# A change to a kernel

A Trainium2 kernel in raw Bass. Each change is traced through the code before it is run; then its result is given, and at the end why.

## The inputs

From the reference program:

~~~python
D_MODEL = 1024
BATCH = 1
SEQ = 512
DEPTH = 2
EPS = 1e-6
ROPE_THETA = 10000.0
NEG = -1e30
TINY = 1e-30
Q_BLOCK = 128
NSA_HEADS = 8
NSA_KV_GROUPS = 2
NSA_HEAD_DIM = 64
CMP_BLOCK = 32
CMP_STRIDE = 16
CMP_HIDDEN = 4 * NSA_HEAD_DIM
SLC_BLOCK = 64
SLC_TOPK = 16
N_LOCAL_FORCED = 2
FORCE_BONUS = 1e4
SLC_Q_BLOCK = 64
WINDOW = 512
MLA_HEADS = 8
MLA_Q_LORA = 256
MLA_KV_LORA = 128
MLA_NOPE = 64
MLA_ROPE = 32
MLA_V = 64
D_FF = 4 * D_MODEL
NSA_Q_COLS = NSA_HEADS * NSA_HEAD_DIM
NSA_KV_COLS = 2 * NSA_KV_GROUPS * NSA_HEAD_DIM
NSA_GATE_COLS = 3 * NSA_HEADS
IN_SPLITS = (NSA_Q_COLS, NSA_KV_COLS, NSA_KV_COLS, NSA_KV_COLS, NSA_GATE_COLS,
             MLA_Q_LORA, MLA_KV_LORA, MLA_ROPE, D_MODEL, D_MODEL)
IN_COLS = sum(IN_SPLITS)
kernel_name = 'hybrid_nsa_mla_gated_block'
_gather_bg = jax.vmap(jax.vmap(lambda t, i: t[i]))
_drawn_inputs = setup_inputs
def setup_inputs(seed: int = 0) -> dict:
    key = jax.random.key(seed)
    ks = jax.random.split(key, 20)
    L = DEPTH
    hd = NSA_HEAD_DIM
    def nrm(k, shape, scale):
        return jax.random.normal(k, shape, jnp.float32) * scale
    def gain(k, shape):
        return 1.0 + nrm(k, shape, 0.02)
    return {
        'x': nrm(ks[0], (BATCH, SEQ, D_MODEL), 1.0),
        'attn_norm': gain(ks[1], (L, D_MODEL)),
        'w_in': nrm(ks[2], (L, D_MODEL, IN_COLS), D_MODEL ** -0.5),
        'cmp_pe': nrm(ks[3], (L, 2, CMP_BLOCK, hd), 0.1),
        'cmp_w1': nrm(ks[4], (L, 2, CMP_BLOCK * hd, CMP_HIDDEN), (CMP_BLOCK * hd) ** -0.5),
        'cmp_w2': nrm(ks[5], (L, 2, CMP_HIDDEN, hd), CMP_HIDDEN ** -0.5),
        'nsa_w_o': nrm(ks[6], (L, NSA_Q_COLS, D_MODEL), NSA_Q_COLS ** -0.5),
        'mla_q_norm': gain(ks[7], (L, MLA_Q_LORA)),
        'mla_kv_norm': gain(ks[8], (L, MLA_KV_LORA)),
        'mla_w_uq': nrm(ks[9], (L, MLA_Q_LORA, MLA_HEADS * (MLA_NOPE + MLA_ROPE)), MLA_Q_LORA ** -0.5),
        'mla_w_ukv': nrm(ks[10], (L, MLA_KV_LORA, MLA_HEADS * (MLA_NOPE + MLA_V)), MLA_KV_LORA ** -0.5),
        'mla_w_o': nrm(ks[11], (L, MLA_HEADS * MLA_V, D_MODEL), (MLA_HEADS * MLA_V) ** -0.5),
        'w_out': nrm(ks[12], (L, D_MODEL, D_MODEL), D_MODEL ** -0.5),
        'mlp_norm': gain(ks[13], (L, D_MODEL)),
        'w_up': nrm(ks[14], (L, D_MODEL, D_FF), D_MODEL ** -0.5),
        'w_down': nrm(ks[15], (L, D_FF, D_MODEL), D_FF ** -0.5),
        'final_norm': gain(ks[16], (D_MODEL,)),
    }
def setup_inputs(seed=0):
    import zlib
    import numpy as np
    out = dict(_drawn_inputs(seed))
    spreads = {}
    factors = {'attn_norm': 8.0,
     'cmp_pe': 2.711,
     'mla_q_norm': 8.0,
     'mla_kv_norm': 8.0,
     'final_norm': 2.846}
    for name, (base, spread) in spreads.items():
        noise = np.random.default_rng([zlib.crc32(name.encode()), seed]).standard_normal(out[name].shape)
        drawn = base * np.exp(spread * noise) if base else spread * noise
        out[name] = jnp.asarray(drawn.astype(out[name].dtype))
    for name, factor in factors.items():
        out[name] = (out[name] * factor).astype(out[name].dtype)
    return out
~~~

## The kernel

This version passes the check below. Parts that the changes do not touch are left out, as marked.

~~~python
from contextlib import ExitStack
import concourse.bass as bass
from concourse import mybir
F32 = mybir.dt.float32
R32 = mybir.dt.float32r
BF16 = mybir.dt.bfloat16
ACT = mybir.ActivationFunctionType
ALU = mybir.AluOpType
AX = mybir.AxisListType
P = 128
L = 2
S = 512
D = 1024
KT = D // P
QT = S // P
HD = 64
HEADS = 8
PAIRS = HEADS // 2
N_CMP = (S - 32) // 16 + 1
NC = 32
# ... lines 21 to 46 left out
SMALL_AT = {("Q", 1): [0], ("CQ", 1): [1], ("CQ", 2): [2], ("Q", 2): [3], ("MISC", 0): [4], ("Q", 3): [5],
            ("GATE", 1): [7], ("GATE", 2): [8], ("GATE", 3): [9]}
def earlier(u):
    if u in SN:
        return SMALL[SN[u] - 2] if SN[u] >= 2 else -1
    return BIG[BN[u] - 2] if BN[u] >= 2 else BN[u] - 2
WUSED0 = 2
NSA_JOBS = [(t, e, br, qt) for t in range(PAIRS) for e in range(2) for br in range(2) for qt in reversed(range(QT))]
MLA_JOBS = [(t, e, 0, qt) for t in range(PAIRS) for e in range(2) for qt in reversed(range(QT))]
JOBS = NSA_JOBS + MLA_JOBS
NJ, NSA_NJ = len(JOBS), len(NSA_JOBS)
NHP = NJ // QT
# ... lines 59 to 67 stand in the diff
FILL[12].append((("WT", 1), 0))
for n in range(len(DURING) * PIECES):
    at = max(n - 1, 0) if n < PIECES else n - 1 + n // PIECES if n < 3 * PIECES else 14 + (n - 3 * PIECES) * 6 // 5
    FILL[at].append((DURING[n // PIECES], n % PIECES))
for item, steps in ((("MLA", 1), (65, 66, 67, 71)), (("MLA", 2), (73, 74, 75, 78)), (("WA", 0), (76, 77, 79, 80)),
                    (("MLA", 3), (81, 82, 83, 86)), (("WA", 1), (84, 85, 87, 88)), (("WA", 2), (90, 91, 93, 94)),
                    (("WA", 3), (96, 97, 98, 99))):
    for piece, i in enumerate(steps):
        FILL[i].append((item, piece))
FIRST_STEP = {item: min(i for i in FILL if (item, 0) in FILL[i]) for item in DURING + LATE}
LAST_STEP = {item: max(i for i in FILL if any(item == x for x, _ in FILL[i])) for item in DURING + LATE}
SPLIT_STEP = {}
# ... lines 80 to 106 left out
for t in (("HT", 1), ("W2V", 0), ("WT", 0), ("WT", 1)):
    BANK[t] = 5
shared = [t for _, t in ENDED if t[0] != "WT"]
# ... lines 110 to 147 left out
def build(nc, units, units_n, params, x_in, tables, cf32, cmasks, gates_dram, out):
    ctx = ExitStack()
    with ctx:
# ... lines 151 to 156 left out
        x = sb("x", [P, KT, S], F32)
        stage = sb("stage", [P, 2, 1024], F32)
        wsplit = sb("wsplit", [P, 2, 2, 1024], R32)
        xg = sb("xg", [P, 2, KT, S], R32)
        area = sb("area", [P, AREA], R32)
        area_b = sb("area_b", [P, 2 * 2 * PT_LEN], R32)
        with nc.sbuf_tensor("csq", [P, 3, S], F32) as csq:
            pass
        pcT = sb("pcT", [P, 2, 2, S], R32)
# ... lines 166 to 168 left out
        cn = sb("cn", [P, 2, 3, S], R32)
        on = sb("on", [P, 2, 3, S], R32)
        vblk = sb("vblk", [P, 2, 4, P], R32)
        F = sb("F", [P, 8, S], F32)
        E = sb("E", [P, 6, S], F32)
        Y = sb("Y", [P, 2, S], F32)
        rs = sb("rs", [P, S], F32)
        kpe = sb("kpe", [P, S], F32)
        rope = sb("rope", [P, 3, S], F32)
# ... lines 178 to 190 left out
        QS = area[:, 0:4096].rearrange("p (h n) -> p h n", h=HEADS)
# ... lines 192 to 201 left out
        kcmp = area_b[:, S + PT_STEP:S + PT_STEP + 4 * NC].rearrange("p (c n) -> p c n", c=2)
        HV = area_b[:, 4352:5376].rearrange("p (c j g n) -> p c j g n", c=2, j=2, g=2)
        ident, mask01 = constf[:, 0, :], constf[:, 1, :].rearrange("p (q n) -> p q n", q=QT)
# ... lines 205 to 210 left out
        TP = [bank("T0"), bank("T1")]
        O = [bank("O0"), bank("O1")]
        PS = G + TP + O
# ... lines 214 to 216 left out
        tbf = E[:, 3:5, :].rearrange("p a n -> p (a n)")
        half_out = [E[:, 4, :], E[:, 5, :], Y[:, 0, :], Y[:, 1, :], rs[:, :], kpe[:, :], E[:, 0, :], E[:, 1, :]]
# ... lines 219 to 239 left out
        def g_tile(t):
            return PS[BANK[t]]
        def last_tile(n):
            return PS[LAST_BANKS[n % 4]]
        def b_tile(m):
            return (SB + TP)[m % 4]
        def pt_view(slot, c, qt):
            if qt < 3:
                t = PT[:, slot, c, 0:QT * PT_STEP].rearrange("p (k n) -> p k n", n=PT_STEP)
                return t[:, 0:qt + 1, qt * P:(qt + 1) * P]
            t = PT[:, slot, c, P:P + QT * PT_STEP].rearrange("p (k n) -> p k n", n=PT_STEP)
            return t[:, 0:QT, 2 * P:3 * P]
        def tp_view(i, qt):
            return TP[i][:, 0:(qt + 1) * P].rearrange("p (k n) -> p k n", n=P)
        def closes(j):
            t, e, br, qt = JOBS[j]
            if qt > 0 or (j < NSA_NJ and br == 0):
                return None
            return (0 if j < NSA_NJ else HEADS) + 2 * t + e
        def o_place(n, c):
# ... lines 260 to 266 stand in the diff
        s_w = sems("s_w0", "s_w1")
        s_wn = sems("s_wn0", "s_wn1")
        s_whi, s_whin = sems("s_whi", "s_whin")
        s_wlon = sems("s_wlon0", "s_wlon1")
        s_wlo = sems("s_wlo0", "s_wlo1")
        s_wused = sem("s_wused")
        s_first = sem("s_first")
        s_gfree = sem("s_gfree")
        s_par = sem("s_par")
        s_sq, s_sqadd = sems("s_sq", "s_sqadd")
        s_ms, s_rms, s_rec, s_diag, s_spread, s_rs = sems("s_ms", "s_rms", "s_rec", "s_diag", "s_spread", "s_rs")
        s_tab = sem("s_tab")
# ... lines 279 to 294 left out
        s_cs, s_cmax, s_cexp, s_cw = sems("s_cs", "s_cmax", "s_cexp", "s_cw")
# ... lines 296 to 343 left out
        def _(pool):
# ... lines 345 to 351 left out
            with pool.Fori(0, L) as l:
                def key_rest(br):
                    pool.wait_ge(s_rhi, l * 6 + (br + 1))
                    for gr in range(2):
                        src = F[64 * gr:64 * gr + 64, 4 + (br + 1) % 2, :]
                        for hf in range(2):
                            ins = pool.tensor_tensor(KN[64 * hf:64 * hf + 64, br, gr, 1, :], src,
                                                     KN[64 * gr:64 * gr + 64, br, gr, 0, :], ALU.subtract)
                    ins.then_inc(s_kl, 1)
                def scale(j):
                    pool.wait_ge(s_rsum, l * (NJ // 2) + (j // 2 + 1))
                    pool.sem_inc(s_stand, 1)
                    t, e, br, qt = JOBS[j]
                    p, col = prob(j, (qt + 1) * P), (1 + br) * HEADS + 2 * t + e
                    pool.tensor_scalar(p, p, rsum[:, j % 8:j % 8 + 1], gt[:, qt, col:col + 1] if j < NSA_NJ else 1.0,
                                       ALU.mult, ALU.mult).then_inc(s_scl, 1)
                def split_lo(u):
                    split_rounded(pool, l, u)
                    pool.tensor_tensor(wslot(u)[:, 1, :], staged(u), wslot(u)[:, 0, :], ALU.subtract)\
                        .then_inc(s_wlo[BN[u] % 2], 1)
                def store_gate(i):
                    pool.wait_ge(s_ty, l * NGATE + (i + 1))
                    pool.sem_inc(s_stand, 1)
                    pool.dma_start(gates_dram[i], Y[:, i % 2, :]).then_inc(s_gst[i % 2], 16)
                def output_rest(n, scaled):
# ... lines 377 to 383 stand in the diff
                    u = max(v for v in SPLIT_STEP if SPLIT_STEP[v] <= FIRST_STEP["MLA", p])
                    split_done(pool, l, u)
                    pool.wait_ge(s_mhi, l * NMHI + (MHI["PE", p] + 1))
                    pool.tensor_tensor(MK[64:128, p % 2, :, 1, :], kpe[64:128, :].unsqueeze(1).broadcast_to([64, 2, S]),
                                       MK[64:128, p % 2, :, 0, :], ALU.subtract).then_inc(s_mlo, 1)
                    pool.wait_ge(s_mlo, l * NMLO + (MLO["PE", p] + 1))
                def mla_query_rest(p, e):
                    pool.wait_ge(s_mhi, l * NMHI + (MHI["MQ", p, e] + 1))
                    pool.tensor_tensor(MQ[:, p % 2, e, 1, :], E[:, e, :], MQ[:, p % 2, e, 0, :], ALU.subtract)\
                        .then_inc(s_mlo, 1)
                def load_gate(m):
                    pool.wait_ge(s_gst[m % 2], l * (16 * KT) + 16 * (m // 2 + 1))
# ... lines 396 to 400 left out
                    pool.dma_start(E[:, 2 + m % 2, :], gates_dram[m]).then_inc(s_ald[m % 2], 16)
                for br in range(2):
                    key_rest(br)
                for i in range(FIRST_GATE):
                    store_gate(i)
                for i in range(STEPS):
                    if i % 2 == 0 and 0 <= i - LAG_SUM < NJ:
                        scale(i - LAG_SUM)
                        scale(i - LAG_SUM + 1)
                    for u in SPLIT_STEP:
                        if SPLIT_STEP[u] == i - 1:
                            split_lo(u)
                    j = i - LAG_O - 2
                    if 0 <= j < NJ and closes(j) is not None:
# ... lines 415 to 421 stand in the diff
                    for m in range(KT):
                        if EMPTY["A", m] == i + 4:
                            load_gate(m)
                    for t in EMPTY_AT[i - 2]:
                        if t[0] == "GATE":
                            store_gate(t[1])
                        if t[0] == "MQ":
                            mla_query_rest(t[1], t[2])
                for y in range(2):
                    pool.wait_ge(s_gst[y], (l + 1) * (16 * KT))
                def load_late_gate(m):
                    if m < 4:
                        pool.wait_ge(s_plo, l * NJ + NJ)
# ... lines 435 to 440 left out
                for m in range(KT):
# ... lines 442 to 446 left out
                    pool.tensor_tensor(H[:, 1, m, :], F[:, 6 + m % 2, :], H[:, 0, m, :], ALU.subtract).then_inc(s_mglo, 1)
# ... lines 448 to 455 left out
        def _(act):
            def split_hi(l, u, f=0):
                split_begins(act, l, u, f)
                act.activation(wslot(u)[:, 0, :], staged(u), ACT.Copy).then_inc(s_whin if u in SN else s_whi, 1)
            def square(n, m, x_ready, gain):
# ... lines 461 to 464 left out
                act.activation(xg[:, 0, m, :], x[:, m, :], ACT.Copy, scale=gain).then_inc(s_xhi, 1)
# ... lines 466 to 468 left out
            def spread(n):
                act.wait_ge(s_spread, n + 1)
                act.activation(rs[:, :], SB[0][:, :], ACT.Copy).then_inc(s_rs, 1)
# ... lines 472 to 480 left out
            with act.Fori(0, L) as l:
                def emptied(t):
                    act.wait_ge(s_gfree, l * NG + (TILE[t] + 1 + GFREE0))
                def swap(r):
# ... lines 485 to 487 left out
                    for q in range(4):
                        o = q ^ 1
                        ins = act.activation(F[32 * q:32 * q + 32, r % 2, :], g_tile(ROPED[r])[32 * o:32 * o + 32, :], ACT.Copy)
                    ins.then_inc(s_rot, 1)
                def q_hi(t):
                    act.wait_ge(s_roped, l * 7 + (t + 4))
                    q = F[:, 4 + (t + 3) % 2, :]
                    act.activation(QS[0:64, 2 * t, :], q[0:64], ACT.Copy, scale=NSA_SCALE)
                    act.activation(QS[64:128, 2 * t + 1, :], q[64:128], ACT.Copy, scale=NSA_SCALE).then_inc(s_rhi, 1)
                def k_hi(br):
                    act.wait_ge(s_roped, l * 7 + (2 + br))
                    for gr in range(2):
                        k = F[64 * gr:64 * gr + 64, 4 + (br + 1) % 2, :]
                        for hf in range(2):
                            ins = act.activation(KN[64 * hf:64 * hf + 64, br, gr, 0, :], k, ACT.Copy)
                    ins.then_inc(s_rhi, 1)
                def v_hi():
                    act.wait_ge(s_rs, l * 2 + 1)
                    act.wait_ge(s_wused, l * NU + (UNIT["V", 1] + 1 + WUSED0))
                    for tt in range(QT):
                        src = SB[tt // 2][:, 256 * (tt % 2):256 * (tt % 2) + 256].rearrange("p (a n) -> p a n", n=HD)
                        dst = VN[:, tt, :, :, 0:HD].rearrange("p b g n -> p (b g) n")
                        ins = act.activation(dst, src, ACT.Copy, scale=rc[:, 0, tt:tt + 1])
                    ins.then_inc(s_vhi, 1)
                def copies(kind):
# ... lines 513 to 515 left out
                    else:
                        emptied(("VC", 0))
                        act.wait_ge(s_tb, l * 2 + 1)
                        src = E[:, 0, :]
                    for gr in range(2):
                        act.activation(E[0:64, 1 + gr, :], src[64 * gr:64 * gr + 64, :], ACT.Copy)
                        ins = act.activation(E[64:128, 1 + gr, 0:S - 1], src[64 * gr:64 * gr + 64, 1:S], ACT.Copy)
                    ins.then_inc(s_cc, 1)
                def blocks_hi(kind):
                    act.wait_ge(s_tb, l * 2 + (kind + 1))
                    act.activation(TB[:, kind, :, 0, :], tbf.rearrange("p (j n) -> p j n", j=16), ACT.Copy)\
                        .then_inc(s_tbhi, 1)
                def nsa_gates():
                    act.wait_ge(s_tgT, l + 1)
                    act.activation(gt[:, :, :], g_tile(("GT", 0))[:, 0:QT * 24].rearrange("p (q n) -> p q n", q=QT),
                                   ACT.Tanh, scale=0.5).then_inc(s_tg, 1)
                def swap_key():
                    act.wait_ge(s_pe1, l + 1)
                    act.activation(F[64:96, 6, :], kpe[96:128, :], ACT.Copy)
                    act.activation(F[96:128, 6, :], kpe[64:96, :], ACT.Copy).then_inc(s_swap, 1)
                def c_square(c):
                    emptied(("CQ", c))
                    act.activation(csq[:, c, :], E[:, c, :], ACT.Square).then_inc(s_csq, 1)
                def c_root():
                    act.wait_ge(s_cms, l + 1)
                    for kind in range(2):
                        ins = act.activation(crc[:, 1, kind, :], g_tile(("CM", 0))[:, QT * kind:QT * kind + QT], ACT.Sqrt,
                                             scale=1.0 / (128 if kind else 256), bias=eps)
                    ins.then_inc(s_crms, 1)
                def c_hi(c):
                    act.wait_ge(s_cf, l * 3 + (c + 1))
                    act.activation(cn[:, 0, c, :], E[:, c, :], ACT.Copy).then_inc(s_chi, 1)
                def hidden_copy(kind):
                    act.wait_ge(s_wused, l * NU + (UNIT["W1", 4 * kind + 3] + 1 + WUSED0))
                    act.activation(F[0:64, 6, 256 * kind:256 * kind + 256], O[kind][64:128, 0:256], ACT.Copy)\
                        .then_inc(s_hcp, 1)
                def hidden_tanh(kind):
                    cols = slice(256 * kind, 256 * kind + 256)
                    act.wait_ge(s_hsum, l * 2 + (kind + 1))
                    act.activation(F[0:64, 6, cols], F[0:64, 7, cols], ACT.Tanh, scale=0.5).then_inc(s_ht, 1)
                def hidden_hi(kind):
                    act.wait_ge(s_hT, l * 2 + (kind + 1))
                    hT = g_tile(("HT", kind))[:, 0:128]
                    if kind == 0:
                        act.activation(HK[:, 0, :, :].rearrange("p j n -> p (j n)"), hT, ACT.Copy, scale=0.5)\
                            .then_inc(s_hThi, 1)
                    else:
                        dst = HV[:, 0, :, :, :].rearrange("p j g (r n) -> p (j g) r n", n=NC)
                        src = hT.rearrange("p (a n) -> p a n", n=NC).unsqueeze(2).broadcast_to([P, 4, 4, NC])
                        act.activation(dst, src, ACT.Copy, scale=0.5).then_inc(s_hThi, 1)
                def kc_hi():
                    act.wait_ge(s_wused, l * NU + (UNIT["W2K", 0] + 1 + WUSED0))
                    act.activation(kcmp[:, 0, :], g_tile(("W2K", 0))[:, 0:64], ACT.Copy).then_inc(s_kchi, 1)
                def vc_hi():
                    act.wait_ge(s_wused, l * NU + (UNIT["W2V", 0] + 1 + WUSED0))
                    for b in range(4):
                        rows = slice(32 * b, 32 * b + 32)
                        src = g_tile(("W2V", 0))[rows, 0:2 * HD].rearrange("p (g n) -> p g n", g=2)
                        ins = act.activation(vblk[rows, :, b, 0:HD], src, ACT.Copy)
                    ins.then_inc(s_kchi, 1)
# ... lines 576 to 582 stand in the diff
                def probs_hi(j):
                    hp, qt = j // QT, JOBS[j][3]
                    act.wait_ge(s_trans, l * NJ + (j + 1))
                    if hp >= 2:
                        act.wait_ge(s_pv, l * NHP + (hp - 1))
                    act.activation(pt_view(hp % 2, 0, qt), tp_view(j % 2, qt), ACT.Copy).then_inc(s_phi, 1)
                def exps(i):
                    w = (JOBS[i][3] + 1) * P
                    act.wait_ge(s_max, l * NJ + (i + 1))
                    act.activation(prob(i, w), SB[i % 2][:, 0:w], ACT.Exp, bias=nmx[:, i % 4:i % 4 + 1],
                                   accum_out=sums[:, i % 4:i % 4 + 1]).then_inc(s_exp, 1)
                def output_hi(j, n):
                    half_ = slice(64 * (n % 2), 64 * (n % 2) + 64)
                    act.wait_ge(s_pv, l * NHP + (j // QT + 1))
                    if n >= 2:
# ... lines 598 to 604 stand in the diff
                    act.activation(Y[:, i % 2, :], Y[:, i % 2, :], ACT.Tanh, scale=0.5).then_inc(s_ty, 1)
                def mla_begin(p):
                    act.wait_ge(s_scores, l * NJ + QK_AFTER[p])
                    if p < 2:
                        for e in range(2):
                            ins = act.activation(MK[64:128, p, e, 0, :], kpe[64:128, :], ACT.Copy)
                        ins.then_inc(s_mhi, 1)
                def mla_q(p, e):
                    emptied(("MQ", p, e))
                    act.activation(MQ[:, p % 2, e, 0, :], E[:, e, :], ACT.Copy).then_inc(s_mhi, 1)
                def mla_k(p):
                    act.wait_ge(s_mready, l * 12 + (3 * p + 3))
                    for e in range(2):
                        ins = act.activation(MK[0:64, p % 2, e, 0, :], g_tile(("MK", p, 0))[64 * e:64 * e + 64, :], ACT.Copy)
                    ins.then_inc(s_mhi, 1)
                def mla_v(p):
                    act.wait_ge(s_pv, l * NHP + V_AFTER[p])
                    act.wait_ge(s_wused, l * NU + (UNIT["MLA", p] + 1 + WUSED0))
                    src = g_tile(("MV", p, 0))[:, :].rearrange("p (a n) -> p a n", n=HD)
                    act.activation(MV[p % 2][:, :, :, 0:HD].rearrange("p t e n -> p (t e) n"), src, ACT.Copy)\
# ... lines 625 to 677 left out
                for i in range(STEPS):
                    if 0 <= i - LAG_SPLIT < NJ:
                        probs_hi(i - LAG_SPLIT)
                    if i < NJ:
# ... lines 682 to 688 left out
                    for t in EMPTY_AT[i]:
                        if t[0] == "WT":
# ... lines 691 to 700 left out
                    j = i - LAG_O
                    if 0 <= j < NJ and closes(j) is not None:
                        output_hi(j, closes(j))
# ... lines 704 to 711 left out
                for m in range(KT):
# ... lines 713 to 715 left out
                    act.activation(H[:, 0, m, :], F[:, 6 + m % 2, :], ACT.Copy).then_inc(s_mghi, 1)
# ... lines 717 to 739 left out
        def _(dve):
            chain = Chain(dve, s_dvec)
            def split_lo(l, u, f=0):
                split_rounded(dve, l, u, f)
                dve.tensor_tensor(wslot(u)[:, 1, :], staged(u), wslot(u)[:, 0, :], ALU.subtract)\
                    .then_inc(s_wlon[SN[u] % 2] if u in SN else s_wlo[BN[u] % 2], 1)
            def rest(out_ap, full, scale, hi):
                return dve.scalar_tensor_tensor(out_ap, full, scale, hi, ALU.mult, ALU.subtract)
            def norm_sum(n, m, gain):
# ... lines 749 to 751 left out
                else:
                    dve.wait_ge(s_sqadd, n * KT + m)
                    dve.tensor_tensor(F[:, 2, :], F[:, 2, :], F[:, m % 2, :], ALU.add).then_inc(s_sqadd, 1)
                dve.wait_ge(s_xhi, n * KT + (m + 1))
                rest(xg[:, 1, m, :], x[:, m, :], gain, xg[:, 0, m, :]).then_inc(s_xlo, 1)
            def norm_diagonals(n):
# ... lines 758 to 761 left out
                dve.tensor_tensor(F[:, 3, :].rearrange("p (q n) -> p q n", q=QT), ident.unsqueeze(1).broadcast_to([P, QT, P]),
# ... lines 763 to 773 left out
            with dve.Fori(0, L) as l:
                def evac(tile, unit, dst):
                    dve.wait_ge(s_wused, l * NU + (UNIT[unit] + 1 + WUSED0))
                    dve.tensor_tensor(dst, g_tile(tile)[:, :], rs[:, :], ALU.mult).then_inc(s_gfree, 1)
# ... lines 778 to 784 left out
                def cosines(r):
# ... lines 786 to 789 left out
                    dve.tensor_tensor(F[:, 2 + r % 2, :], g_tile(ROPED[r])[:, :], cosR, ALU.mult).then_inc(s_cosd, 1)
                def rotated(r):
# ... lines 792 to 800 left out
                    dve.tensor_tensor(F[:, 4 + r % 2, :], F[:, 2 + r % 2, :], F[:, r % 2, :], ALU.add).then_inc(s_roped, 1)
# ... lines 802 to 808 left out
                def blocks(kind):
# ... lines 810 to 813 left out
                    dve.memset(tb[:, :, :, N_CMP:NC], 0.0)
                    tok = E[:, 1:3, :].rearrange("p g (n r) -> p r g n", r=16)[:, 0:16:2]
                    for hf in range(2):
                        pe = par[:, PR_PE + 16 * kind + 8 * hf:PR_PE + 16 * kind + 8 * hf + 8]
                        pe = pe.unsqueeze(2).unsqueeze(3).broadcast_to([P, 8, 2, N_CMP])
                        ins = dve.tensor_tensor(tb[:, 8 * hf:8 * hf + 8, :, 0:N_CMP], tok[:, :, :, hf:hf + N_CMP], pe,
                                                ALU.add)
                    ins.then_inc(s_tb, 1)
                def blocks_lo(kind):
                    dve.wait_ge(s_tbhi, l * 2 + (kind + 1))
                    dve.tensor_tensor(TB[:, kind, :, 1, :], tbf.rearrange("p (j n) -> p j n", j=16), TB[:, kind, :, 0, :],
                                      ALU.subtract)\
                        .then_inc(s_tblo, 1)
                def key_products():
                    own(("MISC", 0))
                    dve.tensor_tensor(kpe[64:128, :], E[64:128, 5, :], tabM[64:128, :], ALU.mult).then_inc(s_pe1, 1)
                def key_sum():
                    dve.wait_ge(s_swap, l + 1)
                    dve.tensor_tensor(kpe[64:128, :], kpe[64:128, :], F[64:128, 6, :], ALU.add).then_inc(s_kpe, 1)
                def nsa_gates():
                    dve.wait_ge(s_tg, l + 1)
                    dve.tensor_scalar(gt[:, :, :], gt[:, :, :], 0.5, 0.5, ALU.mult, ALU.add).then_inc(s_gfree, 1)
                def c_diagonals():
# ... lines 837 to 840 left out
                    for kind in range(2):
                        ins = dve.tensor_tensor(csq[:, kind, :].rearrange("p (q n) -> p q n", q=QT),
                                                ident.unsqueeze(1).broadcast_to([P, QT, P]),
                                                crc[:, 0, kind, :].unsqueeze(2).broadcast_to([P, QT, P]), ALU.mult)
                    ins.then_inc(s_cdiag, 1)
                def c_norm(c):
                    dve.wait_ge(s_cspread, l * 2 + (c // 2 + 1))
                    gain = par[:, PR_QN + c:PR_QN + c + 1]
                    dve.scalar_tensor_tensor(E[:, c, :], E[:, c, :], gain, g_tile(("CB", c // 2))[:, :],
# ... lines 850 to 853 left out
                def c_lo(c):
                    dve.wait_ge(s_chi, l * 3 + (c + 1))
                    dve.tensor_tensor(cn[:, 1, c, :], E[:, c, :], cn[:, 0, c, :], ALU.subtract).then_inc(s_clo, 1)
                def hidden_sum(kind):
                    cols = slice(256 * kind, 256 * kind + 256)
                    dve.wait_ge(s_hcp, l * 2 + (kind + 1))
                    dve.tensor_tensor(F[0:64, 7, cols], O[kind][0:64, 0:256], F[0:64, 6, cols], ALU.add).then_inc(s_hsum, 1)
                def hidden(kind):
                    cols = slice(256 * kind, 256 * kind + 256)
                    dve.wait_ge(s_ht, l * 2 + (kind + 1))
                    dve.scalar_tensor_tensor(F[0:64, 7, cols], F[0:64, 6, cols], 1.0, F[0:64, 7, cols], ALU.add, ALU.mult)\
                        .then_inc(s_hs, 1)
                def hidden_lo(kind):
                    dve.wait_ge(s_hThi, l * 2 + (kind + 1))
                    hT = g_tile(("HT", kind))[:, 0:128]
# ... lines 869 to 871 left out
                    else:
                        hi = HV[:, 0, :, :, :].rearrange("p j g (r n) -> p (j g) r n", n=NC)
                        lo = HV[:, 1, :, :, :].rearrange("p j g (r n) -> p (j g) r n", n=NC)
                        for r in range(4):
                            ins = rest(lo[:, :, r, :], hT.rearrange("p (a n) -> p a n", n=NC), 0.5, hi[:, :, r, :])
                    ins.then_inc(s_gfree, 1)
                def kc_lo():
                    dve.wait_ge(s_kchi, l * 2 + 1)
                    dve.tensor_tensor(kcmp[:, 1, :], g_tile(("W2K", 0))[:, 0:64], kcmp[:, 0, :], ALU.subtract)\
                        .then_inc(s_gfree, 1)
                def vc_lo():
                    dve.wait_ge(s_kchi, l * 2 + 2)
                    for b in range(4):
                        rows = slice(32 * b, 32 * b + 32)
                        src = g_tile(("W2V", 0))[rows, 0:2 * HD].rearrange("p (g n) -> p g n", g=2)
                        ins = dve.tensor_tensor(vblk[rows, :, b, HD:P], src, vblk[rows, :, b, 0:HD], ALU.subtract)
                    ins.then_inc(s_gfree, 1)
                def compressed_max(i):
                    dve.wait_ge(s_cs, l * 2 + (i + 1))
                    sc = g_tile(("CS", i))[:, :].rearrange("p (a n) -> p a n", n=NC)
                    chain.mark(dve.tensor_reduce(small[:, i, 0:16], sc, AX.X, ALU.max, negate=True))
                    chain.wait()
                    dve.wait_ge(s_kl, l * 2 + 2)
                    ins = dve.tensor_tensor(F[:, 4 + i, :].rearrange("p (a n) -> p a n", n=NC), sc,
                                            small[:, i, 0:16].unsqueeze(2).broadcast_to([P, 16, NC]), ALU.add)
                    ins.then_inc(s_cmax, 1)
# ... lines 898 to 905 stand in the diff
                        dve.wait_ge(s_cexp, l * 2 + (i + 1))
                        chain.mark(dve.tensor_tensor(e4, e4, m4, ALU.mult))
                    elif part == 1:
                        chain.wait()
                        chain.mark(dve.tensor_reduce(tot, e3, AX.X, ALU.add))
                        chain.wait()
                        chain.mark(dve.tensor_scalar(tot, tot, TINY, None, ALU.max))
                        chain.wait()
                        chain.mark(dve.reciprocal(tot, tot))
                    else:
                        chain.wait()
                        own(("GT", 0))
                        chain.mark(dve.tensor_tensor(tot.rearrange("p (q h) -> p q h", q=2),
                                                     tot.rearrange("p (q h) -> p q h", q=2),
                                                     gt[:, 2 * i:2 * i + 2, 0:HEADS], ALU.mult))
                        chain.wait()
                        dve.tensor_tensor(e3, e3, tot.unsqueeze(2).broadcast_to([P, 16, NC]), ALU.mult).then_inc(s_cw, 1)
                def compressed_lo(gr):
                    dve.wait_ge(s_cThi, l * 2 + (gr + 1))
                    dve.tensor_tensor(pcT[:, gr, 1, :], g_tile(("WT", gr))[:, :], pcT[:, gr, 0, :], ALU.subtract)\
                        .then_inc(s_gfree, 1)
                def max_of(i):
                    w = (JOBS[i][3] + 1) * P
                    dve.wait_ge(s_scores, l * NJ + (i + 1))
                    dve.tensor_reduce(nmx[:, i % 4:i % 4 + 1], SB[i % 2][:, 0:w], AX.X, ALU.max, negate=True)\
                        .then_inc(s_max, 1)
                def sums_of(j):
                    dve.wait_ge(s_exp, l * NJ + (j + 2))
                    dve.reciprocal(rsum[:, j % 8:j % 8 + 2], sums[:, j % 4:j % 4 + 2]).then_inc(s_rsum, 1)
                def probs_lo(j):
                    slot, qt = (j // QT) % 2, JOBS[j][3]
                    dve.wait_ge(s_phi, l * NJ + (j + 1))
                    dve.tensor_tensor(pt_view(slot, 1, qt), tp_view(j % 2, qt), pt_view(slot, 0, qt), ALU.subtract)\
                        .then_inc(s_plo, 1)
# ... lines 940 to 946 stand in the diff
                        dve.wait_ge(s_mlo, l * NMLO + (MLO["MQ", p - 1, e] + 1))
                    dve.wait_ge(s_mready, l * 12 + (3 * p + e + 1))
                    dve.tensor_tensor(E[:, e, :], g_tile(("MQ", p, e))[:, :], tabM, ALU.mult).then_inc(s_gfree, 1)
                def gated_half(m):
                    if m % 2 == 0:
                        dve.wait_ge(s_first, l * 8 + (m // 2 + 1))
                    else:
                        dve.wait_ge(s_wused, l * NU + (UNIT["WA", m // 2] + 1 + WUSED0))
                    dve.wait_ge(s_ald[m % 2], l * 64 + 16 * (m // 2 + 1))
                    if m in (2, 3):
                        dve.wait_ge(s_gst[m % 2], (l + 1) * (16 * KT))
# ... lines 958 to 963 left out
                    dve.scalar_tensor_tensor(half_out[m], E[:, 2 + m % 2, :], 1.0, g_tile(("A", m))[:, :], ALU.add,
                                             ALU.mult).then_inc(s_gfree, 1)
                def mla_k(p):
                    dve.wait_ge(s_mhi, l * NMHI + (MHI["MK", p, 0] + 1))
                    for e in range(2):
                        ins = dve.tensor_tensor(MK[0:64, p % 2, e, 1, :], g_tile(("MK", p, 0))[64 * e:64 * e + 64, :],
                                                MK[0:64, p % 2, e, 0, :], ALU.subtract)
                    ins.then_inc(s_gfree, 1)
                def mla_v(p):
                    dve.wait_ge(s_mhi, l * NMHI + (MHI["MV", p, 0] + 1))
                    src = g_tile(("MV", p, 0))[:, :].rearrange("p (a n) -> p a n", n=HD)
                    both = MV[p % 2][:, :, :, :].rearrange("p t e n -> p (t e) n")
                    dve.tensor_tensor(both[:, :, HD:P], src, both[:, :, 0:HD], ALU.subtract).then_inc(s_gfree, 1)
# ... lines 977 to 984 left out
                for u, item in enumerate(PREFIX):
# ... lines 986 to 993 left out
                    if name == "VC":
                        evac(item, item, E[:, 0, :])
                    if name == "CQ":
# ... lines 997 to 1000 left out
                        evac(item, item, E[:, i, :])
                    if name == "MISC":
                        evac(item, item, E[:, 5, :])
# ... lines 1004 to 1051 left out
                for i in range(STEPS):
                    if i < NJ:
                        max_of(i)
                    if i % 2 == 0 and 0 <= i - LAG_SUM < NJ:
                        sums_of(i - LAG_SUM)
                    if 0 <= i - LAG_SPLIT < NJ:
                        probs_lo(i - LAG_SPLIT)
# ... lines 1059 to 1062 left out
                    for t in EMPTY_AT[i]:
                        name = t[0]
                        if name == "WT":
# ... lines 1066 to 1077 left out
                    j = i - LAG_O
                    if 0 <= j < NJ and closes(j) is not None:
                        output_lo(closes(j))
# ... lines 1081 to 1084 left out
                for m in range(KT):
# ... lines 1086 to 1090 left out
                    dve.scalar_tensor_tensor(F[:, 4 + m % 2, :], F[:, m % 4, :], 1.0, b_tile(m)[:, :], ALU.add, ALU.mult)\
# ... lines 1092 to 1098 left out
                    dve.tensor_tensor(F[:, 6 + m % 2, :], F[:, 4 + m % 2, :], half_out[m], ALU.add).then_inc(s_mg, 1)
                for m in range(KT):
                    dve.wait_ge(s_wused, l * NU + (U_OUT + m + 1 + WUSED0))
                    dve.scalar_tensor_tensor(x[:, m, :], last_tile(m)[:, :], 0.5, x[:, m, :], ALU.mult, ALU.add)\
# ... lines 1103 to 1105 left out
                def up(f):
                    for m in range(KT):
# ... lines 1108 to 1118 left out
                        dve.tensor_tensor(H[:, 1, m, :], F[:, m % 2, :], H[:, 0, m, :], ALU.subtract).then_inc(s_hlo, 1)
                def down(f, k):
                    dve.wait_ge(s_wused, l * NU + f * U_QUARTER + (U_MLP + KT + k + 1 + WUSED0))
                    dve.tensor_tensor(x[:, k, :], x[:, k, :], last_tile(k)[:, :], ALU.add).then_inc(s_gfree, 1)
# ... lines 1123 to 1137 left out
        def _(pe):
# ... lines 1139 to 1161 left out
            with pe.Fori(0, L) as l:
# ... lines 1163 to 1168 left out
                def project(item, first=None):
                    unit(UNIT[item])
                    free(item)
                    tile(g_tile(item)[:, :], UNIT[item], xg, first)
                def values_of(hf):
                    u = UNIT["V", hf]
                    unit(u)
                    for tt in range(QT):
                        dst = SB[tt // 2][:, 256 * (tt % 2):256 * (tt % 2) + 256]
                        for k in range(4):
                            a, b = rows(xg, 4 * hf + k), wtile(u, k, 256)
                            cols = slice(tt * P, (tt + 1) * P)
                            pe.matmul(dst, a(0)[:, cols], b(0), start=hf == 0 and k == 0 and tt % 2 == 0, stop=False,
                                      skip_group_check=True)
                            pe.matmul(dst, a(0)[:, cols], b(1), start=False, stop=False, skip_group_check=True)
                            ins = pe.matmul(dst, a(1)[:, cols], b(0), start=False, stop=hf == 1 and k == 3,
                                            skip_group_check=True)
                    ins.then_inc(s_wused, 1)
                def gates_T():
# ... lines 1188 to 1190 left out
                    for tt in range(QT):
                        ins = pe.transpose(g_tile(("GT", 0))[:, 24 * tt:24 * tt + 24], E[0:24, 5, tt * P:(tt + 1) * P],
                                           ident[0:24, 0:24])
                    ins.then_inc(s_tgT, 1)
                def hidden(i):
# ... lines 1196 to 1199 left out
                    for c in range(4):
                        j = 4 * (i % 4) + c
                        for b in range(2):
                            ins = pe.matmul(O[kind][:, 0:256], TB[:, kind, j, :, :].rearrange("p c n -> p (c n)"), wtile(u, c, 256)(b),
                                            start=j == 0 and b == 0, stop=j == 15 and b == 1)
                    ins.then_inc(s_wused, 1)
                def hidden_T(kind):
# ... lines 1207 to 1209 left out
                    for c in range(2):
                        ins = pe.transpose(g_tile(("HT", kind))[:, 64 * c:64 * c + 64],
                                           F[0:64, 7, 256 * kind + P * c:256 * kind + P * c + P], ident[0:64, 0:64])
                    ins.then_inc(s_hT, 1)
                def compressed_keys():
# ... lines 1215 to 1217 left out
                    for c in range(2):
                        ins = three(g_tile(("W2K", 0))[:, 0:64], wtile(UNIT["W2K", 0], c), lambda b: HK[:, b, c, :],
                                    c == 0, c == 1)
                    ins.then_inc(s_wused, 1)
                def compressed_values():
# ... lines 1223 to 1225 left out
                    for gr in range(2):
                        for c in range(2):
                            ins = three(g_tile(("W2V", 0))[:, 64 * gr:64 * gr + 64], lambda b: HV[:, b, c, gr, :],
                                        wtile(UNIT["W2V", 0], c, 64), c == 0, c == 1)
                    ins.then_inc(s_wused, 1)
                def compressed_scores(i, piece):
                    dst, q2 = g_tile(("CS", i)), piece // 4
                    qt = 2 * i + q2
# ... lines 1234 to 1237 left out
                    for h in (2 * (piece % 4), 2 * (piece % 4) + 1):
                        for c in range(2):
                            pe.matmul(dst[:, q2 * 256 + h * NC:q2 * 256 + (h + 1) * NC],
                                      QS[:, h, qt * P:(qt + 1) * P], kcmp[:, c, (h // 4) * NC:(h // 4 + 1) * NC],
                                      start=(piece == 0 and h == 0 and c == 0), stop=False, skip_group_check=True)
                    if piece % 4 == 3:
                        ins = pe.matmul(dst[:, q2 * 256:(q2 + 1) * 256], identb,
                                        cmask[:, qt, :].unsqueeze(1).broadcast_to([P, HEADS, NC]),
                                        start=False, stop=(q2 == 1), skip_group_check=True)
                    if piece == 7:
                        ins.then_inc(s_cs, 1)
                def weights_T(gr):
                    free(("WT", gr))
# ... lines 1251 to 1257 stand in the diff
                    free(("CM", 0))
                    pe.wait_ge(s_csq, l * 3 + 3)
                    for kind, tiles in enumerate(((0, 1), (2,))):
                        for tt in range(QT):
                            for c in tiles:
                                ins = pe.matmul(g_tile(("CM", 0))[:, QT * kind + tt:QT * kind + tt + 1],
                                                csq[:, c, tt * P:(tt + 1) * P], ones[:, 0:1], start=c == tiles[0],
                                                stop=c == tiles[-1])
                    ins.then_inc(s_cms, 1)
                def c_spread(kind):
                    free(("CB", kind))
                    pe.wait_ge(s_cdiag, l + 1)
                    pe.matmul(g_tile(("CB", kind))[:, :], ones[:, :], csq[:, kind, :], start=True, stop=True)\
                        .then_inc(s_cspread, 1)
                def gate(i, piece):
                    u, dst = UNIT["GATE", i], g_tile(("GATE", i))[:, :]
# ... lines 1274 to 1280 left out
                def mla(p, piece):
# ... lines 1282 to 1286 left out
                    dst = g_tile(tile_of(("MLA", p), piece))
# ... lines 1288 to 1331 left out
                def scores(i):
                    t, e, br, qt = JOBS[i]
                    w = (qt + 1) * P
                    dst = SB[i % 2]
                    if i >= 2:
                        pe.wait_ge(s_exp, l * NJ + (i - 1))
                    if i < NSA_NJ:
                        for c in range(2):
                            pe.matmul(dst[:, 0:w], QS[:, 2 * t + e, qt * P:w], KN[:, br, t // 2, c, 0:w],
                                      start=(c == 0), stop=False)
                    else:
                        if qt == QT - 1:
                            pe.wait_ge(s_mlo, l * NMLO + (MLO["MQ", t, e] + 1))
                            emptied(("MK", t, 0))
                        three(dst[:, 0:w], lambda c: MQ[:, t % 2, e, c, qt * P:w], lambda c: MK[:, t % 2, e, c, 0:w],
                              True, False)
                    pe.matmul(dst[:, qt * P:w], identb, causal, start=False, stop=True).then_inc(s_scores, 1)
                def turn(j):
                    pe.wait_ge(s_scl, l * NJ + (j + 1))
                    if j >= 2:
                        pe.wait_ge(s_plo, l * NJ + (j - 1))
# ... lines 1353 to 1359 stand in the diff
                    nsa, slot = j < NSA_NJ, (j // QT) % 2
                    n = (0 if nsa else HEADS) + 2 * t + e
                    dst = O[n % 2]
                    opens = kt == QT - 1 and br == 0
                    pe.wait_ge(s_plo, l * NJ + (j + 1))
                    if opens and n == 1:
                        emptied(("WT", 1))
                    if opens and n >= 2:
                        pe.wait_ge(s_ofree, l * NHEAD + (n - 1))
                    if opens and not nsa and e == 0:
                        emptied(("MV", t, 0))
                    if nsa and br == 1 and kt == 0:
                        gr, b = t // 2, 2 * (t % 2) + e
                        emptied(("WT", gr))
                        for c in range(2):
                            pe.matmul(dst[:, :], vblk[:, gr, b, :], pcT[:, gr, c, :], start=False, stop=False,
                                      skip_group_check=True)
                    v = VN[:, kt, br, t // 2, :] if nsa else MV[t % 2][:, kt, e, :]
                    for c in range(2):
                        ins = pe.matmul(dst[:, kt * P:S], v, PT[:, slot, c, kt * S:(kt + 1) * S - kt * P],
                                        start=opens and c == 0, stop=closes(j) is not None and c == 1,
                                        skip_group_check=True)
                    if kt == 0:
                        ins.then_inc(s_pv, 1)
                def nsa_half(i, piece):
                    u, m = UNIT["WA", i], 2 * i + piece // 2
                    if piece == 0:
                        unit(u)
                        pe.wait_ge(s_olo, l * NHEAD + HEADS)
                    if piece % 2 == 0:
                        free(("A", m))
                    for k in (2 * (piece % 2), 2 * (piece % 2) + 1):
                        ins = three(g_tile(("A", m))[:, :], wtile(u, 4 * (m % 2) + k), rows(on if k < 3 else xg, k),
# ... lines 1393 to 1408 left out
                for i in range(STEPS):
                    if i < NJ:
                        scores(i)
                    if 0 <= i - LAG_PV < NJ:
                        values(i - LAG_PV)
                    if 0 <= i - LAG_T < NJ:
                        turn(i - LAG_T)
# ... lines 1416 to 1484 left out
def _columns(w, cols):
    import numpy as np
    w = w[:, cols]
# ... lines 1488 to 1534 left out
def _params(w):
    import numpy as np
    cols = []
    for l in range(L):
        for name in ("attn_norm", "mlp_norm", "mla_q_norm", "mla_kv_norm"):
            cols.append(w[name][l].reshape(-1, P).T)
        for kind in range(2):
            cols.append(w["cmp_pe"][l, kind].reshape(16, P).T)
    cols.append(w["final_norm"].reshape(-1, P).T)
    return np.ascontiguousarray(np.concatenate(cols, axis=1))
def _constants():
    import numpy as np
    def angles(d):
        inv = np.float32(10000.0) ** (-np.arange(0, d, 2, dtype=np.float32) / np.float32(d))
        a = np.arange(S, dtype=np.float32)[None, :] * inv.astype(np.float32)[:, None]
# ... lines 1550 to 1552 left out
    tables = np.stack([np.concatenate([c, c, c, c]), np.concatenate([-s, s, -s, s]),
                       np.concatenate([np.ones((64, S), np.float32), cm, cm, -sm, sm])], axis=1)
    q = np.arange(P)
    seen = (16 * np.arange(NC) + 31)[None, None, :] <= (P * np.arange(QT)[None, :, None] + q[:, None, None])
    seen &= (np.arange(NC) < N_CMP)[None, None, :]
# ... lines 1558 to 1562 left out
def kernel(**inputs):
# ... lines 1564 to 1570 left out
    arrays = {
        "units": units, "units_n": units_n, "params": _params(w), "tables": tables, "cf32": cf, "cmasks": cb,
        "x_in": np.ascontiguousarray(w["x"][0].T.reshape(KT, P, S).transpose(1, 0, 2)),
    }
    nc = bacc.Bacc("TRN2", target_bir_lowering=False, num_devices=1, dynamic_dma_scratch_size=4096)
    ins = {k: nc.dram_tensor(k, v.shape, mb.dt.from_np(v.dtype), kind="ExternalInput").ap() for k, v in arrays.items()}
    gates = nc.dram_tensor("gates", (2 * KT, P, S), mb.dt.float32, kind="Internal").ap()
    out = nc.dram_tensor("out", (KT, P, S), mb.dt.float32, kind="ExternalOutput").ap()
    build(nc, ins["units"], ins["units_n"], ins["params"], ins["x_in"], ins["tables"], ins["cf32"], ins["cmasks"], gates, out)
    r = run(nc, [arrays], core_ids=[0])
    return np.ascontiguousarray(r.results[0]["out"].reshape(D, S).T).reshape(1, S, D)
~~~

## The check

Each version is built for the chip and then run in the instruction-level simulator with its race detector on. The run must end, and the outputs must be finite and agree with the reference within bounds. A version can fail by a data race, a semaphore race, a deadlock, NaN or inf, wrong values, a read of memory that it has not written, or a refusal by the build. The simulator fills memory that was never written with NaN and refuses most reads of bytes that still belong to an earlier tile. The race detector takes semaphore waits and drains, with what follows from them, as order. Queue order serves between TensorE's matmuls and transposes, except in the row-tile case below; on another engine it does not order a compute instruction's write after an earlier compute instruction's read, whatever the distance. It also counts as data races, when nothing orders them, two engines on one PSUM bank and 32-partition quadrant, reads included; two matmuls from different row tiles of one tiling mode into one bank and quadrant; and two Pool instructions in which different Q7 cores both read or both write the same 16 partitions, the cores being counted from each operand's start partition. A wait on an engine's compute instruction covers its earlier compute instructions. Most reads of SBUF or PSUM bytes last written under another tensor's name are refused, padding included.

## Change 1, to the kernel above

~~~diff
--- before.py
+++ after.py
@@ -59,9 +59,9 @@
 NHEAD = 2 * HEADS
 PT_STEP = 384
 PT_LEN = 3 * PT_STEP + S
-LAG_SUM, LAG_T, LAG_SPLIT, LAG_PV, LAG_O = 2, 3, 4, 6, 7
+LAG_SUM, LAG_T, LAG_SPLIT, LAG_PV, LAG_O = 2, 4, 5, 7, 8
 STEPS = NJ + LAG_O + 2
-FR = 4
+PROB_ROWS = [0, 1, 2, 3, 6]
 PIECES = 4
 FILL = {i: [] for i in range(STEPS)}
 FILL[10].append((("WT", 0), 0))
@@ -260,7 +260,7 @@
             tile, half = n // 2, slice(64 * (n % 2), 64 * (n % 2) + 64)
             return on[half, c, tile, :] if tile < 3 else xg[half, c, tile, :]
         def prob(j, w):
-            return F[:, j % FR, 0:w]
+            return F[:, PROB_ROWS[j % len(PROB_ROWS)], 0:w]
         s_const, s_init = sems("s_const", "s_init")
         s_params = sem("s_params")
         s_x = sems("s_x0", "s_x1", "s_x2", "s_x3")
@@ -377,7 +377,7 @@
                     half_ = slice(64 * (n % 2), 64 * (n % 2) + 64)
                     pool.wait_ge(s_scl, l * NJ + scaled)
                     pool.wait_ge(s_ofree, l * NHEAD + (n + 1))
-                    pool.tensor_tensor(o_place(n, 1), F[half_, 5 + 2 * (n % 2), :], F[half_, 4 + 2 * (n % 2), :], ALU.add)\
+                    pool.tensor_tensor(o_place(n, 1), F[half_, 5, :], F[half_, 4, :], ALU.add)\
                         .then_inc(s_olo, 1)
                     pool.wait_ge(s_olo, l * NHEAD + (n + 1))
                 def mla_key_rest(p):
@@ -415,7 +415,7 @@
                         done = [u for u in SPLIT_STEP if SPLIT_STEP[u] < i]
                         if done:
                             split_done(pool, l, max(done))
-                        output_rest(closes(j), min(i - LAG_SUM + 2, NJ))
+                        output_rest(closes(j), min((i - LAG_SUM) // 2 * 2 + 2, NJ))
                     for p in range(2):
                         if FIRST_STEP["MLA", p] == i - 1:
                             mla_key_rest(p)
@@ -576,7 +576,7 @@
                 def compressed_exp(i):
                     act.wait_ge(s_kpe, l + 1)
                     act.wait_ge(s_cmax, l * 2 + (i + 1))
-                    act.activation(F[:, 6 + i, :], F[:, 4 + i, :], ACT.Exp).then_inc(s_cexp, 1)
+                    act.activation(E[:, 3 + i, :], F[:, 4 + i, :], ACT.Exp).then_inc(s_cexp, 1)
                 def compressed_hi(gr):
                     act.wait_ge(s_cT, l * 2 + (gr + 1))
                     act.activation(pcT[:, gr, 0, :], g_tile(("WT", gr))[:, :], ACT.Copy).then_inc(s_cThi, 1)
@@ -598,7 +598,7 @@
                         act.wait_ge(s_olo, l * NHEAD + (n - 1))
                     if n == 6:
                         act.wait_ge(s_wused, l * NU + (UNIT["GATE", NGATE - 1] + 1 + WUSED0))
-                    act.activation(F[half_, 4 + 2 * (n % 2), :], O[n % 2][64:128, :], ACT.Copy)
+                    act.activation(F[half_, 4, :], O[n % 2][64:128, :], ACT.Copy)
                     act.activation(o_place(n, 0), O[n % 2][0:64, :], ACT.Copy).then_inc(s_ohi, 1)
                 def gate_tanh(i):
                     emptied(("GATE", i))
@@ -898,8 +898,8 @@
                     dve.wait_ge(s_cmax, l * 2 + (i + 1))
                     dve.sem_inc(s_gfree, 1)
                 def compressed_weights(i, part):
-                    e4 = F[:, 6 + i, :].rearrange("p (q h n) -> p q h n", q=2, h=HEADS)
-                    e3 = F[:, 6 + i, :].rearrange("p (a n) -> p a n", n=NC)
+                    e4 = E[:, 3 + i, :].rearrange("p (q h n) -> p q h n", q=2, h=HEADS)
+                    e3 = E[:, 3 + i, :].rearrange("p (a n) -> p a n", n=NC)
                     m4 = mask01[:, 2 * i:2 * i + 2, :].unsqueeze(2).broadcast_to([P, 2, HEADS, NC])
                     tot = small[:, 2 + i, 0:16]
                     if part == 0:
@@ -940,7 +940,7 @@
                 def output_lo(n):
                     half_ = slice(64 * (n % 2), 64 * (n % 2) + 64)
                     dve.wait_ge(s_ohi, l * NHEAD + (n + 1))
-                    dve.tensor_tensor(F[half_, 5 + 2 * (n % 2), :], O[n % 2][0:64, :], o_place(n, 0), ALU.subtract)\
+                    dve.tensor_tensor(F[half_, 5, :], O[n % 2][0:64, :], o_place(n, 0), ALU.subtract)\
                         .then_inc(s_ofree, 1)
                 def mla_rotate(p, e):
                     if p > 0:
@@ -1251,7 +1251,7 @@
                     pe.wait_ge(s_cw, l * 2 + 2)
                     for qt in range(QT):
                         cols = (qt % 2) * 256 + gr * P
-                        ins = pe.transpose(g_tile(("WT", gr))[:, qt * P:(qt + 1) * P], F[:, 6 + qt // 2, cols:cols + P],
+                        ins = pe.transpose(g_tile(("WT", gr))[:, qt * P:(qt + 1) * P], E[:, 3 + qt // 2, cols:cols + P],
                                            ident)
                     ins.then_inc(s_cT, 1)
                 def c_mean_squares():
@@ -1353,7 +1353,7 @@
                     else:
                         pe.wait_ge(s_gfree, l * NG + (LAST_T[j] + 1 + GFREE0))
                     for kt in range(JOBS[j][3] + 1):
-                        ins = pe.transpose(TP[j % 2][:, kt * P:(kt + 1) * P], F[:, j % FR, kt * P:(kt + 1) * P], ident)
+                        ins = pe.transpose(TP[j % 2][:, kt * P:(kt + 1) * P], prob(j, S)[:, kt * P:(kt + 1) * P], ident)
                     ins.then_inc(s_trans, 1)
                 def values(j):
                     t, e, br, kt = JOBS[j]
~~~

### Trace

1. The hunks in order.
- Constants: `LAG_T, LAG_SPLIT, LAG_PV, LAG_O` go from 3, 4, 6, 7 to 4, 5, 7, 8; `STEPS` becomes 96+8+2 = 106. `FR = 4` becomes `PROB_ROWS = [0, 1, 2, 3, 6]`.
- `prob`: five slots, F rows 0–3 and 6.
- `output_rest`: reads F rows 5 and 4 for both parities of n (odd n used 7 and 6).
- Its `scaled` argument gets a new rounding.
- `compressed_exp`: writes E rows 3, 4 in place of F rows 6, 7.
- `output_hi`: writes F row 4.
- `compressed_weights`: works in E 3, 4.
- `output_lo`: writes F row 5.
- `weights_T`: transposes from E 3, 4.
- `turn`: reads through `prob(j, S)`.

2. Prob ring. `exps(i)` writes slot i%5, last held by job i-5. Its last reader is `turn(i-5)`, on PE at step (i-5)+4 = i-1. `scores(i)` is issued at step i, after it; matmuls complete in program order by the Trainium skill's TensorE page. `max_of(i)` waits `s_scores` and `exps(i)` waits `s_max`. Samples: `exps(5)` (row 0) follows `turn(0)` of step 4; `exps(9)` (row 6) follows `turn(4)` of step 8; `exps(95)` (row 0) follows `turn(90)` of step 94. With four slots this lag would put `turn(i-4)` after `scores(i)`, so the fifth slot is needed and suffices. `sums` and `nmx` are mod 4 and `rsum` mod 8; `sums` and `rsum` are driven by `LAG_SUM`, which stays 2.

3. Other users of row 6. `swap_key` writes F[64:128, 6] and `key_sum` reads it; the `hidden_*` functions use F[0:64, 6]. The first probability there is `exps(4)`. Could a DVE reader be outstanding? `exps(4)` waits for `max_of(4)`, which covers earlier DVE instructions. `hidden_T` reads row 7, not 6. HT tiles are not in the printed `FILL`, which begins with WT at 10 and 12, and bank 5 passes from HT and W2V to WT, so hidden work precedes WT. Its exact calls are left out. At the layer's end DVE writes F[6+m%2] after its own `probs_lo` of all jobs; each of those had `s_phi`, hence `s_trans`, behind it. Late gates for m<4 wait `s_plo` at NJ. Row 6 closes on the printed lines.

4. Output scratch. Does head n overwrite head n-1's row 4 before Pool reads it? `half_` is 64*(n%2): even heads use partitions 0–63, odd heads 64–127. The bytes are shared only with head n-2. `output_hi(n)` for n ≥ 2 waits `s_olo` ≥ n-1, which is head n-2's `output_rest`. `output_lo(n)` waits `s_ohi` n+1 and inherits that order for row 5. Pool waits `s_ofree` n+1, set by DVE after `s_ohi`, so both inputs are ready. Both Pool inputs start in the same half. The question closes on the half.

5. First use of F[64:128, 4:6] by n=1, at step 15+8 = 23. Among the earlier readers are `key_rest` on Pool, whose `s_kl` DVE waits in `compressed_max`, and `compressed_exp` on ACT, whose `s_cexp` leads to `s_cw`, PE's transposes and later `s_pv`, waited for by `output_hi`. At the end DVE writes F[4+m%2] after a `b_tile` whose sum needs every MLA head, head 15 included; the PE wait for it is in left-out lines, but the operand itself comes from that Pool instruction.

6. Compressed weights in E 3, 4. The previous owner is `tbf`: DVE `blocks`, ACT `blocks_hi`, DVE `blocks_lo`. `compressed_exp` waits `s_cmax`, a DVE increment; `blocks_lo` waited `s_tbhi`, so ACT's reads are covered too if kind 1's DVE work stands ahead of `compressed_max`. That call order is left out, though W2V must leave bank 5 before WT. Both rows are fully written (`E[:, 3 + i, :]`, 512 columns) before reading. `e3`, `e4` and the transposes all moved together. Other users: CQ evacuates to rows 0–2, copies use 0–2, MISC uses 5, MLA queries 0 and 1.

7. Later owners of E 3, 4. `load_gate` with odd m writes row 3; `half_out[0]` is row 4. WT transposes are PE steps 10 and 12; A tiles begin at 76. Pool's `scale` waits `s_rsum`, from `s_exp`, `s_max` and `s_scores`, whose matmul follows the transposes. DVE's `gated_half(0)` waits `s_first` from PE. Both are ordered, and so is layer 1's `memset` of `tb`.

8. Rounding of `scaled`. Closing jobs are 7, 15, …, 63, 67, …, 95, all odd. Pool handles them at i = j+10, odd: 17, 25, 105. Scales are issued at even steps only, so i = 17 has issued through job 15: 16. The expression gives 15//2*2+2 = 16. At i=105: 103//2*2+2 = 104, clipped to 96. The old expression would wait for 17 at step 17, which Pool itself could issue only at 18: a deadlock. The new one is exact. Step 105 is the last of 106, so head 15 is served.

9. Pipeline. `turn(j)` at step j+4 waits `s_scl` j+1, issued by Pool at j+1 or j+2, and `s_plo` j-1, job j-2, at DVE step j+3. `probs_hi(j)` at j+5 waits that turn. For PT reuse, `probs_hi(4hp)` at 4hp+5 waits `s_pv` hp-1, given by `values(4hp-5)` at PE step 4hp+2. `values(j)` at j+7 waits `s_plo` from j+5. `output_hi(j)` at j+8 waits `s_pv` from j+7. No wait points forward.

10. O banks. NSA head n opens at step 8n+7; head n-2 closes with job 8n-9, evacuated at 8n-1. MLA head 10 opens with job 72 at step 79; head 8 closes with job 67, evacuated at 75. Head 1 opens at 15, WT 1 is made at 12. All have room.

11. Fixed fill steps against later `values`. Does `mla_v` block ACT before PE can supply `s_pv`? `MV[0]` reused by p=2 needs `values(71)`, now PE step 78; the tile's piece is at 78, and at each PE step `values` precedes the printed `turn`; `probs_hi(71)` is ACT step 76. For p=3: `values(79)` at 86, piece at 86, `probs_hi(79)` at 84. For p=1, even the last NSA job 63 is `values` step 70, piece 71. WA 0 at 76 waits `s_olo` 8, Pool step 73. `V_AFTER` is left out; for p=0 nothing printed decides it.

12. `turn`'s operand: `prob(j, S)[:, kt*P:(kt+1)*P]` is the 128-column slice in the slot `exps` wrote. E and F are both F32, so `weights_T` keeps its dtype. No allocation changes.

13. Weighing. The riskiest new access is `exps` into row 6 under the longer turn lag; `scores(i)` following `turn(i-5)` closes it. The shared rows 4 and 5 close on the partition halves, the Pool count on 16 at step 17. What remains is left-out call placement (`V_AFTER`, the place of `blocks_lo(1)`). No fault follows from the printed lines; the forecast is a pass.

Verdict before the run: it passes the check (chance of passing: 84 in 100).

### Result

The version passed the check.

## Why change 1 passed

A near version deadlocked:

~~~text
DeadlockException: Deadlock detected!
simulate(): machine quiescent with 7 timeline(s) still parked — deadlock:
  Core 0: PL waits for an instruction of its own.
  The program has branches, so an instruction said to be still to come may never run.
  Core 0: PL is stuck at I-830 (EventSemaphore, just before kernel.py:380): s_scl (Sem184) is 16 and must be >= 17. PL I-733 (TensorScalarPtr, kernel.py:366) adds 1 on each pass of its loop, and PL is stuck in that loop at I-830; 95 more instructions would add to it.
[cut]
~~~

From that version to this one:

~~~diff
--- before.py
+++ after.py
@@ -416,5 +416,5 @@
                         if done:
                             split_done(pool, l, max(done))
-                        output_rest(closes(j), min(i - LAG_SUM + 2, NJ))
+                        output_rest(closes(j), min((i - LAG_SUM) // 2 * 2 + 2, NJ))
                     for p in range(2):
                         if FIRST_STEP["MLA", p] == i - 1:
~~~

The place most likely to break is Pool's wait in `output_rest` on the count that its own `scale` instructions raise. Pool issues `scale` only at even steps, two jobs at a time, and `output_rest` then waits on `s_scl`, which Pool's own `scale` increments. Every closing job is odd (7, 15, … 95). With `LAG_O` at 8, Pool handles it at i = j + 10, an odd step: 17 for job 7. By then `scale` has run for jobs 0 to 15, so `s_scl` is 16. The new argument gives (17 - 2) // 2 * 2 + 2 = 16, exactly what has been issued.

The near version kept `min(i - LAG_SUM + 2, NJ)`, which asks for 17. Job 16's `scale` stands at step 18, behind the wait in the same in-order program, so Pool waits for itself. Its message says this: `s_scl` is 16 and must be at least 17, with 95 more instructions of that loop body that would add to it. In the kernel before the change, `LAG_O` was 7, so i was 16, an even step, and the old expression gave 16. The deciding rule, from the code, is that an engine must not wait for an increment that its own later instruction makes.

The longer lag also keeps a probability alive through step j + 4. Five slots in `PROB_ROWS` cover it: `turn(i-5)` precedes `scores(i)` on TensorE, and `exps(i)` follows that through `s_scores` and `s_max`.

On a chip. No chip run of this version is shown, and a pass in the simulator leaves that open.

The trace in hindsight. The forecast was right. Step 8 decided it: it computed 16 against 17 at step 17 and named the deadlock of the old expression, which the near run then showed with the same two numbers. Step 2 gave the reason for the fifth slot. Steps 3, 6 and 11 rested in part on left-out lines: the calls of the `hidden` functions, the place of `blocks_lo` before `compressed_max`, and `V_AFTER`; step 5 left the wait before the last `b_tile` to unseen lines. The pass settles these doubts for the simulator only.

To carry over. When a pipeline lag changes by an odd amount in a kernel that issues some work in pairs, recompute every wait count derived from the step index, and check that the waiting engine has already issued the increments it asks of itself.
